# A change to a kernel

A Trainium2 kernel in Tile for eight cores. Each change is traced through the code before it is run; then its result is given, and at the end why.

## The inputs

From the reference program:

~~~python
D_MODEL = 1024
BATCH = 1
SEQ = 1024
DEPTH = 1
MIX_WIDTH = D_MODEL
HGRN_WIDTH = MIX_WIDTH // 2
HGRN_HEADS = 4
HGRN_HEAD_DIM = HGRN_WIDTH // HGRN_HEADS
CONV_WIDTH = MIX_WIDTH - HGRN_WIDTH
CONV_GROUPS = 8
CONV_K = 3
FFN_CONV_K = 3
D_FF = 2816
CHUNK = 64
EPS = 1e-6
IN_COLS = 4 * HGRN_WIDTH + 3 * CONV_WIDTH
kernel_name = "hgrn2_shortconv_parallel_hybrid"
_drawn_inputs = setup_float32
def setup_float32(seed: int = 0) -> dict:
    key = jax.random.key(0)
    ks = jax.random.split(key, 14)
    f32 = jnp.float32
    def gain(k, shape):
        return 1.0 + 0.05 * jax.random.normal(k, shape, f32)
    return {
        "x": jax.random.normal(ks[0], (BATCH, SEQ, D_MODEL), f32),
        "lb_param": jax.random.normal(ks[1], (DEPTH, HGRN_WIDTH), f32),
        "w_in": jax.random.normal(ks[2], (DEPTH, D_MODEL, IN_COLS), f32) * D_MODEL ** -0.5,
        "w_out": jax.random.normal(ks[3], (DEPTH, MIX_WIDTH, D_MODEL), f32) * MIX_WIDTH ** -0.5,
        "conv_w": jax.random.normal(ks[4], (DEPTH, CONV_K, CONV_WIDTH), f32) * CONV_K ** -0.5,
        "ffn_w_up": jax.random.normal(ks[5], (DEPTH, D_MODEL, 2 * D_FF), f32) * D_MODEL ** -0.5,
        "ffn_conv_w": jax.random.normal(ks[6], (DEPTH, FFN_CONV_K, 2 * D_FF), f32) * FFN_CONV_K ** -0.5,
        "ffn_w_down": jax.random.normal(ks[7], (DEPTH, D_FF, D_MODEL), f32) * D_FF ** -0.5,
        "hgrn_norm_g": gain(ks[8], (DEPTH, HGRN_WIDTH)),
        "pre_mix_g": gain(ks[9], (DEPTH, D_MODEL)),
        "post_mix_g": gain(ks[10], (DEPTH, D_MODEL)),
        "pre_ffn_g": gain(ks[11], (DEPTH, D_MODEL)),
        "post_ffn_g": gain(ks[12], (DEPTH, D_MODEL)),
    }
def setup_float32(seed=0):
    import zlib
    import numpy as np
    out = dict(_drawn_inputs(seed))
    spreads = {}
    factors = {'hgrn_norm_g': 2.737}
    for name, (base, spread) in spreads.items():
        noise = np.random.default_rng([zlib.crc32(name.encode()), seed]).standard_normal(out[name].shape)
        drawn = base * np.exp(spread * noise) if base else spread * noise
        out[name] = __import__('jax').numpy.asarray(drawn.astype(out[name].dtype))
    for name, factor in factors.items():
        out[name] = (out[name] * factor).astype(out[name].dtype)
    return out
def setup_inputs():
    return {k: jnp.asarray(v).astype(jnp.bfloat16) for k, v in setup_float32(0).items()}
~~~

## The kernel

This version passes the check below. Parts that the changes do not touch are left out, as marked.

~~~python
import ml_dtypes
import numpy as np
import concourse.bass as bass
from concourse import mybir
from concourse.libnrt import PhysicalAddress, get_dma_mask_from_physical, logical_to_physical_core_id
BF = mybir.dt.bfloat16
F32 = mybir.dt.float32
I32 = mybir.dt.int32
AF = mybir.ActivationFunctionType
OP = mybir.AluOpType
ENG = mybir.EngineType
EPS = 1e-6
GROUPS = [list(range(8))]
SENT = 16 * 3 + 32 + 4 + 16 + 64 + 32 + 24
LEVELS = (0, 1, 2, 4, 8, 16)
def input_shard_spec():
    return {}
def p2p(tc, cc, moves, waits=None, done=None):
    for arm in tc.SwitchCoreId([ENG.Pool], n=128):
        me, base, node = arm.logical % 8, arm.logical - arm.logical % 8, int(arm) // 128
        legs = []
        for d, dst, src, sem, n in moves(me):
            phys = logical_to_physical_core_id(base + d, node, trn_type="TRN2")
            legs.append((get_dma_mask_from_physical(arm.pa.phys, phys), phys, dst, src, sem, n))
        taken, transfers = 0, []
        for reach, phys, dst, src, sem, n in sorted(legs, key=lambda leg: bin(leg[0]).count("1")):
            free = [i for i in range(16) if (reach & ~taken) >> i & 1][:n]
            assert len(free) == n
            mask = sum(1 << i for i in free)
            taken |= mask
            to = bass.Dst(dst, rid=arm.pa.rid, pnc=PhysicalAddress.from_phys(phys).pnc, write_sem=sem.sem)
            transfers.append(bass.RemoteDMATransfer(
                dma_engine_mask=mask, srcs=[src], dsts=[to], alu_op=bass.HOSTGEN_ALU_COPY))
        if transfers:
            cc.remote_dma_fused(transfers, local_sem=done)
        for sem, inc, acquired in (waits(me) if waits else ()):
            cc.wait_inc(sem, inc, acquire=acquired, block_collective=not acquired)
def level_masks():
    s = np.arange(128)[:, None] % 32
    t = np.arange(32)[None, :]
    out = [(s == t)]
    for m in LEVELS[1:]:
        out.append((s // (2 * m) == t // (2 * m)) & (s // m % 2 == 0) & (t // m % 2 == 1))
    return np.stack(out, 1).astype(ml_dtypes.bfloat16)
def kernel(tc, ins, outs):
    nc = tc.nc
    V, S, T, G = nc.vector, nc.scalar, nc.tensor, nc.gpsimd
    x, w_in, w_out = ins["x"][0], ins["w_in"][0], ins["w_out"][0]
    w_up, w_dn = ins["ffn_w_up"][0], ins["ffn_w_down"][0]
    pid = nc.partition_id()
    q, e = pid // 2, pid % 2
    ident_d = nc.inline_tensor(np.eye(128, dtype=ml_dtypes.bfloat16), name="c_ident")
    lmask_d = nc.inline_tensor(level_masks(), name="c_lmask")
    flags = np.zeros((8, 128, 14), np.float32)
    for r in range(8):
        for j in range(3):
            flags[r, :, 2 * j:2 * j + 2] = j < r // 2
# ... lines 58 to 61 left out
    with tc.sbuf_pool(name="sb", bufs=1) as sb, tc.sbuf_pool(name="wk", bufs=2) as wk, \
            tc.sbuf_pool(name="uw", bufs=3) as uw, \
            tc.psum_pool(name="ps", bufs=7) as pp, tc.psum_pool(name="pw", bufs=1) as pw, \
            tc.manual_schedule(engines={ENG.PE, ENG.Activation, ENG.DVE, ENG.Pool, ENG.SP}):
        def psum(shape, dt=F32):
            return pp.tile(shape, dt, name="bank", tag="bank")
        bulk, depth = [], 4
        def load(out, in_, pieces=2):
            n = out.shape[1]
            pieces = min(n, pieces)
            cuts = [n * i // pieces for i in range(pieces + 1)]
            for a, b in zip(cuts, cuts[1:]):
                i = nc.sync.dma_start(out=out[:, a:b], in_=in_[:, a:b])
                if len(bulk) >= depth:
                    after(i, bulk[-depth])
                bulk.append(i)
        def after(late, early):
            tc.add_manual_dep(late.ins, early.ins.name, mybir.DependencyInfo(
                mybir.DependencyClass.Sync, mybir.DependencyReason.DATA), reason="bound the loads in flight")
        eps = sb.tile([128, 1], F32, name="eps")
        V.memset(eps[:], EPS)
        probe = sb.tile([128, 1], F32, name="probe")
        S.activation(out=probe[:], in_=eps[:], func=AF.Sqrt)
        xt = sb.tile([128, 2, 1024], BF, name="xt", tag="xt")
        xh = sb.tile([128, 1024], BF, name="xh", tag="xh")
        for t in range(2):
            nc.sync.dma_start(out=xt[:, t, :], in_=x[bass.ds(q * 256 + 128 * t, 128), :])
        ident = sb.tile([128, 128], BF, name="ident")
        S.dma_start(out=ident[:], in_=ident_d[:, :])
        S.dma_start(out=xh[0:2, :], in_=x[bass.ds((q * 256 + 1022) % 1024, 2), :])
        vrow1 = sb.tile([8, 128], BF, name="vrow1")
        S.dma_start(out=vrow1[:], in_=ins["pre_mix_g"][0].rearrange("(k p) -> k p", p=128))
        def load_cols(name, col):
            t = sb.tile([128, 8, 256], BF, name=name, tag=name)
            load(t[:], w_in[:, bass.ds(e * 256 + col, 256)].rearrange("(k p) c -> p k c", p=128))
            return t
        wf = load_cols("wf", 512)
        wq = load_cols("wq", 0)
        flag = sb.tile([128, 14], F32, name="flag")
        G.dma_start(out=flag[:], in_=flag_d[bass.ds(pid, 1), :, :].rearrange("a p f -> p (a f)"))
        vrow = sb.tile([82, 128], BF, name="vrow")
        G.dma_start(out=vrow[0:8, :], in_=ins["pre_ffn_g"][0].rearrange("(k p) -> k p", p=128))
        G.dma_start(out=vrow[8:10, :], in_=ins["hgrn_norm_g"][0, bass.ds(e * 256, 256)].rearrange("(k p) -> k p", p=128))
        wi = load_cols("wi", 1024)
        for t in range(3):
            G.dma_start(out=vrow[10 + 2 * t:12 + 2 * t, :],
                              in_=ins["conv_w"][0, t, bass.ds(e * 256, 256)].rearrange("(k p) -> k p", p=128))
        lmask = sb.tile([128, 6, 32], BF, name="lmask")
        G.dma_start(out=lmask[:], in_=lmask_d[:, :, :])
        wg = load_cols("wg", 1536)
        for t in range(3):
            for half in range(2):
                r0 = 16 + 33 * half + 11 * t
                G.dma_start(out=vrow[r0:r0 + 11, :],
                                  in_=ins["ffn_conv_w"][0, t, bass.ds(e * 1408 + 2816 * half, 1408)].rearrange("(k p) -> k p", p=128))
        xo = sb.tile([128, 2, 1024], BF, name="xo", tag="xt")
        wgc = load_cols("wgc", 2560)
        wch = load_cols("wch", 3072)
        wgb = load_cols("wgb", 2048)
        depth = 2
        wo = sb.tile([128, 8, 1024], BF, name="wo")
        for i, row in enumerate((512 + e * 256, e * 256, 768 - e * 256, 256 - e * 256)):
            load(wo[:, 2 * i:2 * i + 2, :], w_out[bass.ds(row, 256), :].rearrange("(k p) c -> p k c", p=128))
        nc.sync.dma_start(out=xo[:, 0, :], in_=x[bass.ds(pid * 128, 128), :])
        gpm = sb.tile([128, 1024], BF, name="gpm")
        load(gpm[:], ins["post_mix_g"][0:1, :].to_broadcast([128, 1024]), 1)
        depth = 3
        up = []
        for a, b in ((0, 2), (2, 4), (4, 6), (6, 8), (8, 11)):
            pair = []
            for half in range(2):
                t = sb.tile([128, 8, (b - a) * 128], BF, name=f"wu{a}_{half}")
                load(t[:], w_up[:, bass.ds(e * 1408 + 2816 * half + a * 128, (b - a) * 128)].rearrange("(k p) c -> p k c", p=128))
                pair.append(t)
            up += [(pair, i - a) for i in range(a, b)]
        wd = []
        for i, old in enumerate(("wf", "wq", "wi", "wg", "wgc", "wch")):
            t = sb.tile([128, 4, 512], BF, name=f"wd{i}", tag=old)
            a = 4 * i
            for lo, hi, base in ((0, 11, e * 1408), (11, 22, (1 - e) * 1408 - 1408)):
                j0, j1 = max(a, lo), min(a + 4, hi)
                if j0 < j1:
                    load(t[:, j0 - a:j1 - a, :], w_dn[bass.ds(base + j0 * 128, (j1 - j0) * 128), bass.ds(e * 512, 512)]
                         .rearrange("(k p) c -> p k c", p=128))
            wd.append(t)
        gpf = sb.tile([128, 1024], BF, name="gpf", tag="xh")
        load(gpf[:, 0:512], ins["post_ffn_g"][0:1, bass.ds(e * 512, 512)].to_broadcast([128, 512]), 1)
        st_tx = sb.tile([128, 130], F32, name="st_tx")
        st_rx = sb.tile([128, 4, 130], F32, name="st_rx")
        mxc = sb.tile([128, 2, 128], BF, name="mxc")
        mxh = sb.tile([128, 2, 128], BF, name="mxh")
        h2o = sb.tile([128, 8, 128], BF, name="h2o")
        h2p = sb.tile([128, 8, 128], BF, name="h2p")
        hl_tx = sb.tile([128, 16], BF, name="hl_tx")
        hl_rx = sb.tile([128, 2, 16], BF, name="hl_rx")
        xr = sb.tile([128, 2, 512], BF, name="xr")
        act = sb.tile([128, 11, 256], BF, name="act")
        act_rx = sb.tile([128, 11, 256], BF, name="act_rx")
        sy_tx = [sb.tile([128, 1], F32, name=f"sy_tx{t}") for t in range(2)]
        sy_rx = [sb.tile([128, 1], F32, name=f"sy_rx{t}") for t in range(2)]
        o_rx = [sb.tile([128, 4, 2, 512], BF, name="o_rx0"),
                sb.tile([128, 2, 4, 2, 256], BF, name="o_rx1")]
        zero_w = sb.tile([128, 512], BF, name="zero_w")
        V.memset(zero_w[:], 0.0)
        ones_w = sb.tile([128, 128], BF, name="ones_w")
        V.memset(ones_w[:], 1.0)
        suf = sb.tile([128, 2, 256], BF, name="suf")
        V.memset(suf[:, :, 255:256], 1.0)
        sc = sb.tile([128, 2, 2, 128], BF, name="sc")
        G.memset(sc[:], 0.0)
        wj = sb.tile([128, 3, 2], F32, name="wj")
        G.memset(wj[:, 2, :], 1.0)
        warm = pw.tile([128, 512], F32, name="warm")
        def spin(n):
            for _ in range(n):
                T.matmul(warm[:], lhsT=zero_w[:, 0:128], rhs=zero_w[:], start=True, stop=True)
        def rstd_act(ss, n, cols=1, name="ra"):
            r = wk.tile([128, cols], F32, name=f"{name}{cols}")[:]
            S.activation(out=r, in_=ss, func=AF.Sqrt, scale=1.0 / n, bias=eps[:])
            V.reciprocal(r, r)
            return r
        def rstd_parts(squares, n, name):
            parts = wk.tile([128, 3], F32, name=f"{name}p")
            squares(0, parts[:, 0:1])
            V.tensor_scalar(out=parts[:, 2:3], in0=parts[:, 0:1], scalar1=1.0 / n, scalar2=EPS, op0=OP.mult, op1=OP.add)
            squares(1, parts[:, 1:2])
            r = wk.tile([128, 1], F32, name=f"{name}r")[:]
            S.activation(out=r, in_=parts[:, 1:2], func=AF.Sqrt, scale=1.0 / n, bias=parts[:, 2:3])
            return r
        with tc.collective(replica_groups=GROUPS, sems=17, shared_outs=[
                st_rx[:], mxc[:], mxh[:], h2p[:], hl_rx[:], xr[:], act_rx[:], sy_rx[0][:], sy_rx[1][:], o_rx[0][:], o_rx[1][:]]) as cc:
            (sem_st, sem_mc, sem_mh, sem_h0, sem_h1, sem_hl, sem_x, sem_a0, sem_a1, sem_a2, sem_a3, sem_s0, sem_s1,
             sem_o0, sem_o1, sem_o2, sem_out) = cc.sems
            def send(moves):
                p2p(tc, cc, moves, done=sem_out)
            def swap(src, dst, sem):
                send(lambda r: [(r ^ 1, dst, src, sem, 16)])
                cc.wait_inc(sem, 16, acquire=[dst])
            spin(9)
            vps = psum([128, 8], BF)
            T.transpose(vps[:], vrow1[:], ident[0:8, 0:8])
            gmix = sb.tile([128, 8], F32, name="gmix")
            hT = sb.tile([128, 8, 260], BF, name="hT", tag="hT")
            junk = sb.tile([128, 1024], BF, name="junk")
            part = sb.tile([128, 2, 3], F32, name="part")
            rx = sb.tile([128, 2], F32, name="rx")
            sqx = wk.tile([128, 1024], BF, name="mg")
            dgx = [sb.tile([128, 128], BF, name=f"dgx{t}") for t in range(2)]
            def x_squares(t):
                S.activation(out=junk[:, 0:512], in_=xt[:, t, 0:512], func=AF.Square, accum_out=part[:, t, 0:1])
                V.scalar_tensor_tensor(out=sqx[:, 0:512], in0=xt[:, t, 512:1024], scalar=1.0, in1=xt[:, t, 512:1024], op0=OP.mult, op1=OP.mult, accum_out=part[:, t, 1:2])
                V.tensor_scalar(out=part[:, t, 2:3], in0=part[:, t, 1:2], scalar1=1.0 / 1024, scalar2=EPS, op0=OP.mult, op1=OP.add)
                S.activation(out=rx[:, t:t + 1], in_=part[:, t, 0:1], func=AF.Sqrt, scale=1.0 / 1024, bias=part[:, t, 2:3])
            def x_diag(t):
                V.reciprocal(rx[:, t:t + 1], rx[:, t:t + 1])
                V.tensor_scalar(out=dgx[t][:], in0=ident[:], scalar1=rx[:, t:t + 1], scalar2=None, op0=OP.mult)
            def x_transposes(t):
                tp = [psum([128, 4, 128]) for _ in range(2)]
                for k in range(8):
                    T.matmul(tp[k // 4][:, k % 4, :], lhsT=xt[:, t, 128 * k:128 * k + 128], rhs=dgx[t][:], start=True, stop=True)
                return tp
            def x_evac(eng, t, i, tp):
                c0 = 2 + 128 * t
                if eng is V:
                    V.tensor_tensor(out=hT[:, 4 * i:4 * i + 4, c0:c0 + 128], in0=tp[i][:],
                                    in1=gmix[:, 4 * i:4 * i + 4].unsqueeze(2).to_broadcast([128, 4, 128]), op=OP.mult)
                    return
                for k in range(4 * i, 4 * i + 4):
                    S.activation(out=hT[:, k, c0:c0 + 128], in_=tp[i][:, k - 4 * i, :], func=AF.Copy, scale=gmix[:, k:k + 1])
            tph = psum([128, 8, 2], BF)
            for k in range(8):
                T.transpose(tph[:, k, :], xh[0:2, 128 * k:128 * k + 128], ident[0:2, 0:2])
            sqh = sb.tile([128, 8, 2], BF, name="sqh")
            x_squares(0)
            S.activation(out=sqh[:], in_=tph[:], func=AF.Square)
            x_diag(0)
            V.tensor_copy(gmix[:], vps[:])
            spin(4)
            tp0 = x_transposes(0)
            x_squares(1)
            for k in range(4):
                S.activation(out=hT[:, k, 2:130], in_=tp0[0][:, k, :], func=AF.Copy, scale=gmix[:, k:k + 1])
            ssh = psum([128, 2])
            for k in range(8):
                T.matmul(ssh[:], lhsT=ones_w[:], rhs=sqh[:, k, :], start=k == 0, stop=k == 7)
            rh = wk.tile([128, 2], F32, name="rh")
            x_diag(1)
            x_evac(V, 0, 1, tp0)
            spin(2)
            tp1 = x_transposes(1)
            S.activation(out=rh[:], in_=ssh[:], func=AF.Sqrt, scale=1.0 / 1024, bias=eps[:])
            x_evac(V, 1, 0, tp1)
            x_evac(S, 1, 1, tp1)
            S.activation(out=probe[:], in_=eps[:], func=AF.Sigmoid)
            xg = sb.tile([128, 8, 2], F32, name="xg")
            P1f = sb.tile([128, 512], F32, name="P1")
            P = {1: P1f}
            P1 = P1f[:].rearrange("p (h s) -> p h s", h=2)
            K1 = sb.tile([128, 2, 256], BF, name="K1")
            def feat(w, h):
                ps = psum([128, 256])
                for k in range(8):
                    T.matmul(ps[:], lhsT=w[:, k, 128 * h:128 * h + 128], rhs=hT[:, k, 2:258], start=k == 0, stop=k == 7)
                return ps
            V.reciprocal(rh[:], rh[:])
            V.tensor_tensor(out=xg[:], in0=tph[:], in1=gmix[:].unsqueeze(2).to_broadcast([128, 8, 2]), op=OP.mult)
            V.tensor_tensor(out=hT[:, :, 0:2], in0=xg[:], in1=rh[:].unsqueeze(1).to_broadcast([128, 8, 2]), op=OP.mult)
            fps = [psum([128, 256]) for _ in range(2)]
            for t in range(2):
                for h in range(2):
                    for k in range(8):
                        T.matmul(fps[h][:, 128 * t:128 * t + 128], lhsT=wf[:, k, 128 * h:128 * h + 128], rhs=hT[:, k, 2 + 128 * t:130 + 128 * t], start=k == 0, stop=k == 7)
            for h in range(2):
                S.activation(out=P1[:, h, :], in_=fps[h][:], func=AF.Sigmoid)
            for h in range(2):
                S.activation(out=K1[:, h, :], in_=fps[h][:], func=AF.Sigmoid, scale=-1.0)
            Qz = sb.tile([128, 2, 256], BF, name="Qz")
            gz = sb.tile([128, 2, 256], BF, name="gz")
            vv = sb.tile([128, 2, 256], BF, name="vv")
            K256 = sb.tile([128, 2, 256], BF, name="K256")
            kt = sb.tile([128, 4, 128], BF, name="kt")
            def values(t):
                ps = psum([128, 256])
                for k in range(8):
                    T.matmul(ps[:], lhsT=hT[:, k, 2 + 128 * t:130 + 128 * t], rhs=wi[:, k, :], start=k == 0, stop=k == 7)
                S.activation(out=vv[:, t, :], in_=ps[:], func=AF.Copy, scale=float(128 ** -0.5))
            def suffix(h):
                V.tensor_tensor_scan(out=suf[:, h, 254::-1], data0=P1[:, h, 255:0:-1], data1=P1[:, h, 255:0:-1], initial=1.0, op0=OP.mult, op1=OP.bypass)
            K, Q = {1: K1[:]}, {0: Qz[:]}
            def siblings(m, side):
                pv = P[m][:].rearrange("p (n two) -> p n two", two=2)
                return pv[:, :, side].unsqueeze(2).to_broadcast([128, 256 // m, m])
            def block(ap, m, side):
                return ap.rearrange("p h s -> p (h s)").rearrange("p (n two m) -> p n two m", two=2, m=m)[:, :, side, :]
            def p_level(m):
                pv = P[m][:].rearrange("p (n two) -> p n two", two=2)
                P[2 * m] = sb.tile([128, 256 // m], F32, name=f"P{2 * m}")
                V.tensor_tensor(out=P[2 * m][:], in0=pv[:, :, 0], in1=pv[:, :, 1], op=OP.mult)
            def copy_on(eng, out, in_):
                if eng is S:
                    S.activation(out=out, in_=in_, func=AF.Copy)
                else:
                    eng.tensor_copy(out, in_)
            def k_level(m):
                new = sb.tile([128, 2, 256], BF, name=f"K{2 * m}")[:]
                G.tensor_tensor(out=block(new, m, 0), in0=block(K[m], m, 0), in1=siblings(m, 1), op=OP.mult)
                G.tensor_copy(block(new, m, 1), block(K[m], m, 1))
                K[2 * m] = new
            def q_level(m, cp=S):
                new = sb.tile([128, 2, 256], BF, name=f"Q{max(1, 2 * m)}")[:]
                if m == 0:
                    V.tensor_tensor(out=new, in0=Q[0], in1=P1, op=OP.mult)
                    Q[1] = new
                    return
                V.tensor_tensor(out=block(new, m, 1), in0=block(Q[m], m, 1), in1=siblings(m, 0), op=OP.mult)
                copy_on(cp, block(new, m, 0), block(Q[m], m, 0))
                Q[2 * m] = new
            def fine_scores(t):
                fine = psum([128, 6, 2, 32])
                for i, m in enumerate(LEVELS):
                    for h in range(2):
                        for b in range(0, 128, 32):
                            ts = slice(128 * t + b, 128 * t + b + 32)
                            T.matmul(fine[b:b + 32, i, h, :], lhsT=K[max(m, 1)][:, h, ts], rhs=Q[m][:, h, ts], start=True, stop=True)
                return fine
            def coarse_scores():
                coarse = psum([128, 2, 2, 128])
                for t in range(2):
                    for m in (32, 64):
                        for h in range(2):
                            for b in range(0, 128, 2 * m):
                                T.matmul(coarse[b:b + m, t, h, b + m:b + 2 * m], lhsT=K[m][:, h, 128 * t + b:128 * t + b + m],
                                         rhs=Q[m][:, h, 128 * t + b + m:128 * t + b + 2 * m], start=True, stop=True)
                return coarse
            def far_scores(coarse):
                for m in (32, 64):
                    for b in range(0, 128, 2 * m):
                        S.activation(out=sc[b:b + m, :, :, b + m:b + 2 * m], in_=coarse[b:b + m, :, :, b + m:b + 2 * m], func=AF.Copy)
            def near_scores(fine):
                lv = wk.tile([128, 6, 2, 2, 32], BF, name="lv", bufs=1)
                for t in range(2):
                    V.tensor_tensor(out=lv[:, :, t], in0=fine[t][:], in1=lmask[:].unsqueeze(2).to_broadcast([128, 6, 2, 32]), op=OP.mult)
                V.tensor_tensor(out=lv[:, 0:3], in0=lv[:, 0:3], in1=lv[:, 3:6], op=OP.add)
                V.tensor_tensor(out=lv[:, 0], in0=lv[:, 0], in1=lv[:, 1], op=OP.add)
                V.tensor_tensor(out=lv[:, 0], in0=lv[:, 0], in1=lv[:, 2], op=OP.add)
                for b in range(0, 128, 32):
                    copy_on(S if b % 64 else V, sc[b:b + 32, :, :, b:b + 32], lv[b:b + 32, 0])
            mixc = sb.tile([128, 2, 2, 128], BF, name="mixc")
            mixh = sb.tile([128, 2, 2, 128], BF, name="mixh")
            pr = sb.tile([128, 2, 258], BF, name="pr")
            taps = sb.tile([128, 6, 128], BF, name="taps")
            def conv_mm(w, c, lo):
                ps = psum([128, 258 - lo])
                for k in range(8):
                    T.matmul(ps[:], lhsT=w[:, k, 128 * c:128 * c + 128], rhs=hT[:, k, lo:258], start=k == 0, stop=k == 7)
                return ps
            def conv_taps(c):
                ps = psum([128, 256])
                for tap in range(3):
                    T.matmul(ps[:], lhsT=taps[:, 2 * tap + c, :], rhs=pr[:, c, tap:tap + 256], start=tap == 0, stop=tap == 2)
                return ps
            def heads(t, qs, sx):
                ot = psum([128, 2, 128])
                for h in range(2):
                    v = [vv[:, i, 128 * h:128 * h + 128] for i in range(2)]
                    terms = [(qs[:, h, :], sj[:, j, h, :]) for j in range(3)] + [(sc[:, t, h, :], v[t])]
                    if t:
                        terms.append((sx[:, h, :], v[0]))
                    for i, (a, b) in enumerate(terms):
                        T.matmul(ot[:, h, :], lhsT=a, rhs=b, start=i == 0, stop=i == len(terms) - 1)
                return ot
            def head_norm(ot):
                hs = sb.tile([128, 4], F32, name="hs")
                for t in range(2):
                    for h in range(2):
                        sq = wk.tile([128, 128], BF, name="sq")
                        S.activation(out=sq[:], in_=ot[t][:, h, :], func=AF.Square, accum_out=hs[:, 2 * t + h:2 * t + h + 1])
                r = rstd_act(hs[:], 128, cols=4)
                on = sb.tile([128, 2, 2, 128], BF, name="on")
                for h in range(2):
                    V.tensor_scalar(out=on[:, 0, h, :], in0=ot[0][:, h, :], scalar1=r[:, h:h + 1], scalar2=None, op0=OP.mult)
                    S.activation(out=on[:, 1, h, :], in_=ot[1][:, h, :], func=AF.Copy, scale=r[:, 2 + h:3 + h])
                return on
            def head_transposes(on):
                otp = psum([128, 2, 256], BF)
                for t in range(2):
                    for h in range(2):
                        T.transpose(otp[:, h, 128 * t:128 * t + 128], on[:, t, h, :], ident[:])
                return otp
            def halves(ap):
                return ap.rearrange("p (t s) -> p t s", t=2)
            def head_gate(otp):
                for h in range(2):
                    V.scalar_tensor_tensor(out=mixh[:, :, h, :], in0=halves(otp[:, h, :]), scalar=vec[:, 8 + h:9 + h],
                                           in1=halves(gz[:, h, :]), op0=OP.mult, op1=OP.mult)
            def deal(src, dst, sem):
                send(lambda r: [(r ^ 1, dst[:], src[:, 1 - r % 2], sem, 16)])
                cc.wait_inc(sem, 16, acquire=[dst[:]])
            def project(pair, lhs, w0, first=False, last=False):
                for c in range(2):
                    for k in range(2):
                        T.matmul(pair[c][:], lhsT=lhs(k), rhs=wo[:, w0 + k, 512 * c:512 * c + 512],
                                 start=first and k == 0, stop=last and k == 1)
            def own(mix):
                flat = mix[:].rearrange("p t c s -> p (t c s)")
                return lambda k: flat[:, bass.ds(e * 256 + 128 * k, 128)]
            def other(mx):
                return lambda k: mx[:, k, :]
            h2B = sb.tile([128, 8, 134], BF, name="h2B")
            xb = sb.tile([128, 1024], BF, name="xb")
            class mid_norm:
                def __init__(self, pair):
                    self.pair = pair
                def scale(self):
                    pair = self.pair
                    mg = wk.tile([128, 1024], BF, name="mg")
                    def mix_squares(c, out):
                        cs = slice(512 * c, 512 * c + 512)
                        S.activation(out=junk[:, cs], in_=pair[c][:], func=AF.Square, accum_out=out)
                        if c == 0:
                            V.tensor_tensor(out=mg[:, cs], in0=pair[c][:], in1=gpm[:, cs], op=OP.mult)
# ... lines 423 to 429 left out
                    def residual_squares(c, out):
                        cs = slice(512 * c, 512 * c + 512)
                        S.activation(out=junk[:, cs], in_=xb[:, cs], func=AF.Square, accum_out=out)
                    r2 = rstd_parts(residual_squares, 1024, "r2")
                    S.activation(out=probe[:], in_=eps[:], func=AF.Silu)
                    V.reciprocal(r2, r2)
                    dg = wk.tile([128, 128], BF, name="dg2")
                    V.tensor_scalar(out=dg[:], in0=ident[:], scalar1=r2, scalar2=None, op0=OP.mult)
                    return dg
            def mid_transposes(dg):
                groups = ((0, 4, V), (4, 7, S), (7, 8, V))
                for a, b, eng in groups:
                    tp = psum([128, b - a, 128])
                    for k in range(a, b):
                        T.matmul(tp[:, k - a, :], lhsT=xb[:, 128 * k:128 * k + 128], rhs=dg[:], start=True, stop=True)
                    if eng is V:
                        V.tensor_tensor(out=h2o[:, a:b, :], in0=tp[:], in1=vec[:, a:b].unsqueeze(2).to_broadcast([128, b - a, 128]), op=OP.mult)
                        continue
                    for k in range(a, b):
                        S.activation(out=h2o[:, k, :], in_=tp[:, k - a, :], func=AF.Copy, scale=vec[:, k:k + 1])
            pending = []
            NA, LAST = 4, 2
            def ffn_mm(i, rhs, n):
                pair, j = up[i]
                ps = []
                for half in range(2):
                    bank = psum([128, n])
                    for k in range(8):
                        T.matmul(bank[:], lhsT=pair[half][:, k, 128 * j:128 * j + 128], rhs=rhs[:, k, :], start=k == 0, stop=k == 7)
                    ps.append(bank)
                return ps
            def ffn_steps(i, rhs, n, outs_):
                m = n - 2
                cw = [[vec[:, 16 + 33 * half + 11 * tap + i:17 + 33 * half + 11 * tap + i] for tap in range(3)] for half in range(2)]
                st = {}
                def first():
                    ps = st["ps"] = ffn_mm(i, rhs, n)
                    u0 = st["u0"] = uw.tile([128, 2, 258], F32, name="u0")
                    S.activation(out=u0[:, 0, 0:m], in_=ps[0][:, 0:m], func=AF.Copy, scale=cw[0][0])
                    S.activation(out=u0[:, 1, 0:m], in_=ps[1][:, 0:m], func=AF.Copy, scale=cw[1][0])
                    V.scalar_tensor_tensor(out=u0[:, 0, 0:m], in0=ps[0][:, 1:m + 1], scalar=cw[0][1], in1=u0[:, 0, 0:m], op0=OP.mult, op1=OP.add)
                def second():
                    ps, u0 = st["ps"], st["u0"]
                    V.scalar_tensor_tensor(out=u0[:, 1, 0:m], in0=ps[1][:, 1:m + 1], scalar=cw[1][1], in1=u0[:, 1, 0:m], op0=OP.mult, op1=OP.add)
                    V.scalar_tensor_tensor(out=u0[:, 0, 0:m], in0=ps[0][:, 2:m + 2], scalar=cw[0][2], in1=u0[:, 0, 0:m], op0=OP.mult, op1=OP.add)
                def third():
                    ps, u0 = st["ps"], st["u0"]
                    uv = uw.tile([128, 258], BF, name="uv")
                    V.scalar_tensor_tensor(out=uv[:, 0:m], in0=ps[1][:, 2:m + 2], scalar=cw[1][2], in1=u0[:, 1, 0:m], op0=OP.mult, op1=OP.add)
                    pending.append((u0, uv, m, outs_))
                return [first, second, third]
            def ffn_finish():
                u0, uv, m, outs_ = pending.pop(0)
                sg = wk.tile([128, 258], BF, name="sg")
                S.activation(out=sg[:, 0:m], in_=u0[:, 0, 0:m], func=AF.Silu)
                for a, b, dst_ in outs_:
                    G.tensor_tensor(out=dst_, in0=sg[:, a:b], in1=uv[:, a:b], op=OP.mult)
            def ffn(i, rhs, n, outs_):
                for step in ffn_steps(i, rhs, n, outs_):
                    step()
                while len(pending) > 1:
                    ffn_finish()
            def tokens(i, tile, a, n):
                return act[:, i, bass.ds(tile * 128 + a, n)]
            def ffn_first(i):
                return ffn_steps(i, h2o, 128, [(0, 126, tokens(i, e, 2, 126))])
            suffix(0)
            k_level(1)
            suffix(1)
            for h in range(2):
                V.tensor_tensor(out=K256[:, h, :], in0=K1[:, h, :], in1=suf[:, h, :], op=OP.mult)
            p_level(1)
            k_level(2)
            p_level(2)
            k_level(4)
            p_level(4)
            k_level(8)
            for h in range(2):
                ps = feat(wq, h)
                S.activation(out=Qz[:, h, :], in_=ps[:], func=AF.Silu)
            ktp = psum([128, 4, 128], BF)
            for h in range(2):
                for t in range(2):
                    T.transpose(ktp[:, 2 * h + t, :], K256[:, h, 128 * t:128 * t + 128], ident[:])
            V.tensor_copy(kt[:], ktp[:])
            V.tensor_tensor(out=st_tx[:, 128:130].unsqueeze(2), in0=suf[:, :, 0:1], in1=P1[:, :, 0:1], op=OP.mult)
            q_level(0)
            q_level(1)
# ... lines 518 to 527 left out
            gps = [feat(wg, 0)]
            dst = psum([128, 2, 128])
            for h in range(2):
                for t in range(2):
                    T.matmul(dst[:, h, :], lhsT=kt[:, 2 * h + t, :], rhs=vv[:, t, 128 * h:128 * h + 128], start=t == 0, stop=t == 1)
            S.activation(out=st_tx[:, 0:128].bitcast(BF), in_=dst[:].rearrange("p a b -> p (a b)"), func=AF.Copy)
            send(lambda r: [(2 * j + r % 2, st_rx[:, r // 2, :], st_tx[:], sem_st, 4) for j in range(4)])
            cc.wait_inc(sem_st, 16, acquire=[st_rx[:]])
            k_level(64)
            gps.append(feat(wg, 1))
# ... lines 538 to 540 left out
            q_level(32, cp=V)
            vps2 = psum([128, 82], BF)
            T.transpose(vps2[:], vrow[:], ident[0:82, 0:82])
            vec = sb.tile([128, 82], F32, name="vec")
            pc = [conv_mm(wgc, 0, 0)]
            q_level(64, cp=V)
            for h in range(2):
                S.activation(out=gz[:, h, :], in_=gps[h][:], func=AF.Silu)
            S.activation(out=vec[:], in_=vps2[:], func=AF.Copy)
            S.activation(out=probe[:], in_=eps[:], func=AF.Sqrt)
            Qs = sb.tile([128, 2, 128], BF, name="Qs")
            for h in range(2):
                S.activation(out=Qs[:, h, :], in_=Q[128][:, h, 128:256], func=AF.Copy, scale=P[128][:, 2 * h:2 * h + 1])
            coarse = coarse_scores()
            sxp = psum([128, 2, 128])
            for h in range(2):
                T.matmul(sxp[:, h, :], lhsT=K[128][:, h, 0:128], rhs=Q[128][:, h, 128:256], start=True, stop=True)
            pj = sb.tile([128, 3, 2], F32, name="pj")
            sj = sb.tile([128, 3, 2, 128], BF, name="sj")
            G.tensor_tensor(out=pj[:], in0=st_rx[:, 0:3, 128:130], in1=flag[:, 0:6].rearrange("p (j h) -> p j h", h=2), op=OP.mult)
            G.tensor_tensor(out=pj[:], in0=pj[:], in1=flag[:, 6:12].rearrange("p (j h) -> p j h", h=2), op=OP.add)
            G.tensor_copy(wj[:, 1, :], pj[:, 2, :])
# ... lines 563 to 565 left out
            sx = sb.tile([128, 2, 128], BF, name="sx")
            S.activation(out=sx[:], in_=sxp[:], func=AF.Copy)
            near_scores(fine)
            for j in range(3):
                for h in range(2):
                    part = st_rx[:, j, 64 * h:64 * h + 64].bitcast(BF)
                    if h == 0:
                        V.tensor_scalar(out=sj[:, j, h, :], in0=part, scalar1=pj[:, j, h:h + 1], scalar2=None, op0=OP.mult)
                    else:
                        S.activation(out=sj[:, j, h, :], in_=part, func=AF.Copy, scale=pj[:, j, h:h + 1])
            pc.append(conv_mm(wgc, 1, 0))
            gc = sb.tile([128, 2, 258], BF, name="gc", tag="gc")
            for c in range(2):
                S.activation(out=gc[:, c, :], in_=pc[c][:], func=AF.Copy)
            ph = [conv_mm(wch, 0, 0)]
            ot = [heads(0, Q[128][:, :, 0:128], None), heads(1, Qs, sx)]
# ... lines 582 to 592 left out
            bb = sb.tile([128, 2, 258], BF, name="bb", tag="gc")
# ... lines 594 to 610 left out
            for i, sem in enumerate((sem_h0, sem_h1)):
                send(lambda r: [(r ^ 1, h2p[:, 4 * i:4 * i + 4], h2o[:, 4 * i:4 * i + 4], sem, 16)])
                cc.wait_inc(sem, 16, acquire=[h2p[:, 4 * i:4 * i + 4]])
            V.tensor_scalar(out=hl_tx[:].rearrange("p (k t) -> p k t", t=2), in0=h2o[:, :, 126:128], scalar1=flag[:, 13:14], scalar2=None, op0=OP.mult)
            send(lambda r: [((r + 1) % 8, hl_rx[:, 0], hl_tx[:], sem_hl, 2), ((r + 2) % 8, hl_rx[:, 1], hl_tx[:], sem_hl, 2)] if r % 2 else
                [(r, hl_rx[:, 1], hl_tx[:], sem_hl, 2), (r + 1, hl_rx[:, 0], hl_tx[:], sem_hl, 2)])
            cc.wait_inc(sem_hl, 4, acquire=[hl_rx[:]])
            h2 = sb.tile([128, 8, 260], BF, name="h2", tag="hT")
            G.tensor_copy(h2[:, :, 2:130], h2o[:])
# ... lines 620 to 629 left out
            send(lambda r: [(2 * (r // 2) + c, xr[:, r % 2], xb[:, 512 * c:512 * c + 512], sem_x, 8) for c in range(2)])
            cc.wait_inc(sem_x, 16, acquire=[xr[:]])
            def send_act(a, b, sem):
                swap(act[:, a:b, :], act_rx[:, a:b, :], sem)
# ... lines 634 to 649 left out
            def down(t):
                sources = [(act, 0), (act_rx, 11)]
                terms = [(src, k, w + k) for ks in (range(NA, 11), range(LAST), range(LAST, NA)) for src, w in sources for k in ks]
                early, late = terms[:LAST - NA], terms[LAST - NA:]
                ps = [psum([128, 256]) for _ in range(2)]
                steps = [(c, *term) for some in (early, late) for c in range(2) for term in some]
                if t:
                    steps.sort(key=lambda step: step[0])
                for c, src, k, w in steps:
                    T.matmul(ps[c][:], lhsT=src[:, k, 128 * t:128 * t + 128], rhs=wd[w // 4][:, w % 4, 256 * c:256 * c + 256],
                             start=w == NA, stop=w == 11 + NA - 1)
                return ps
            rows = outs[0][0].rearrange("(q t p) d -> t p q d", t=2, p=128)
            def last_norm(t, y, sem):
                part = sb.tile([128, 2], F32, name=f"part{t}")
                yg = wk.tile([128, 1024], BF, name="mg")
# ... lines 666 to 672 left out
                tot = sb.tile([128, 1], F32, name=f"tot{t}")
                V.tensor_tensor(out=tot[:], in0=sy_tx[t][:], in1=sy_rx[t][:], op=OP.add)
                return yg, rstd_act(tot[:], 1024)
            o_tx = [sb.tile([128, 512], BF, name=f"o_tx{t}") for t in range(2)]
            def finish(t, yg, r, a, b):
                if a == 0:
                    V.tensor_scalar(out=yg[:, 0:512], in0=yg[:, 0:512], scalar1=r, scalar2=None, op0=OP.mult)
                V.tensor_tensor(out=o_tx[t][:, a:b], in0=yg[:, a:b], in1=xr[:, t, a:b], op=OP.add)
                return o_tx[t][:, a:b]
            def to_rank0(src, dst, sem):
                send(lambda r: [(0, dst(r), src, sem, 8)] if r else [])
# ... lines 684 to 703 left out
~~~

## The check

Each version is built for the chip and then run in the instruction-level simulator with its race detector on. The run must end, and the outputs must be finite and agree with the reference within bounds. A version can fail by a data race, a semaphore race, a deadlock, NaN or inf, wrong values, a read of memory that it has not written, or a refusal by the build. The simulator fills memory that was never written with NaN and refuses most reads of bytes that still belong to an earlier tile. Tile gives a tile its slot at its first write; tiles of one tag take their slots in the order in which the code first writes them, while other ready work may be reordered; a deadlock over slots is found when the kernel is built. The race detector takes semaphore waits and drains, with what follows from them, as order. Queue order serves between TensorE's matmuls and transposes, except in the row-tile case below; on another engine it does not order a compute instruction's write after an earlier compute instruction's read, whatever the distance. It also counts as data races, when nothing orders them, two engines on one PSUM bank and 32-partition quadrant, reads included; two matmuls from different row tiles of one tiling mode into one bank and quadrant; and two Pool instructions in which different Q7 cores both read or both write the same 16 partitions, the cores being counted from each operand's start partition. A wait on an engine's compute instruction covers its earlier compute instructions. Most reads of SBUF or PSUM bytes last written under another tensor's name are refused, padding included.

## Change 1, to the kernel above

~~~diff
--- before.py
+++ after.py
@@ -11,10 +11,10 @@
 ENG = mybir.EngineType
 EPS = 1e-6
 GROUPS = [list(range(8))]
-SENT = 16 * 3 + 32 + 4 + 16 + 64 + 32 + 24
+SENT = 16 * 3 + 32 + 4 + 16 + 64 + 32 + 24 + 4
 LEVELS = (0, 1, 2, 4, 8, 16)
 def input_shard_spec():
-    return {}
+    return {"x": (None, ("core_a", "core_b"), None)}
 def p2p(tc, cc, moves, waits=None, done=None):
     for arm in tc.SwitchCoreId([ENG.Pool], n=128):
         me, base, node = arm.logical % 8, arm.logical - arm.logical % 8, int(arm) // 128
@@ -47,8 +47,6 @@
     V, S, T, G = nc.vector, nc.scalar, nc.tensor, nc.gpsimd
     x, w_in, w_out = ins["x"][0], ins["w_in"][0], ins["w_out"][0]
     w_up, w_dn = ins["ffn_w_up"][0], ins["ffn_w_down"][0]
-    pid = nc.partition_id()
-    q, e = pid // 2, pid % 2
     ident_d = nc.inline_tensor(np.eye(128, dtype=ml_dtypes.bfloat16), name="c_ident")
     lmask_d = nc.inline_tensor(level_masks(), name="c_lmask")
     flags = np.zeros((8, 128, 14), np.float32)
@@ -66,12 +64,12 @@
         def psum(shape, dt=F32):
             return pp.tile(shape, dt, name="bank", tag="bank")
         bulk, depth = [], 4
-        def load(out, in_, pieces=2):
+        def load(out, in_, pieces=2, eng=nc.sync):
             n = out.shape[1]
             pieces = min(n, pieces)
             cuts = [n * i // pieces for i in range(pieces + 1)]
             for a, b in zip(cuts, cuts[1:]):
-                i = nc.sync.dma_start(out=out[:, a:b], in_=in_[:, a:b])
+                i = eng.dma_start(out=out[:, a:b], in_=in_[:, a:b])
                 if len(bulk) >= depth:
                     after(i, bulk[-depth])
                 bulk.append(i)
@@ -83,19 +81,19 @@
         probe = sb.tile([128, 1], F32, name="probe")
         S.activation(out=probe[:], in_=eps[:], func=AF.Sqrt)
         xt = sb.tile([128, 2, 1024], BF, name="xt", tag="xt")
-        xh = sb.tile([128, 1024], BF, name="xh", tag="xh")
         for t in range(2):
-            nc.sync.dma_start(out=xt[:, t, :], in_=x[bass.ds(q * 256 + 128 * t, 128), :])
+            nc.sync.dma_start(out=xt[:, t, :], in_=x[128 * t:128 * t + 128, :])
         ident = sb.tile([128, 128], BF, name="ident")
-        S.dma_start(out=ident[:], in_=ident_d[:, :])
-        S.dma_start(out=xh[0:2, :], in_=x[bass.ds((q * 256 + 1022) % 1024, 2), :])
+        nc.sync.dma_start(out=ident[:], in_=ident_d[:, :])
         vrow1 = sb.tile([8, 128], BF, name="vrow1")
-        S.dma_start(out=vrow1[:], in_=ins["pre_mix_g"][0].rearrange("(k p) -> k p", p=128))
-        def load_cols(name, col):
+        nc.sync.dma_start(out=vrow1[:], in_=ins["pre_mix_g"][0].rearrange("(k p) -> k p", p=128))
+        pid = nc.partition_id()
+        q, e = pid // 2, pid % 2
+        def load_cols(name, col, eng=nc.sync):
             t = sb.tile([128, 8, 256], BF, name=name, tag=name)
-            load(t[:], w_in[:, bass.ds(e * 256 + col, 256)].rearrange("(k p) c -> p k c", p=128))
+            load(t[:], w_in[:, bass.ds(e * 256 + col, 256)].rearrange("(k p) c -> p k c", p=128), eng=eng)
             return t
-        wf = load_cols("wf", 512)
+        wf = load_cols("wf", 512, eng=S)
         wq = load_cols("wq", 0)
         flag = sb.tile([128, 14], F32, name="flag")
         G.dma_start(out=flag[:], in_=flag_d[bass.ds(pid, 1), :, :].rearrange("a p f -> p (a f)"))
@@ -103,17 +101,14 @@
         G.dma_start(out=vrow[0:8, :], in_=ins["pre_ffn_g"][0].rearrange("(k p) -> k p", p=128))
         G.dma_start(out=vrow[8:10, :], in_=ins["hgrn_norm_g"][0, bass.ds(e * 256, 256)].rearrange("(k p) -> k p", p=128))
         wi = load_cols("wi", 1024)
-        for t in range(3):
-            G.dma_start(out=vrow[10 + 2 * t:12 + 2 * t, :],
-                              in_=ins["conv_w"][0, t, bass.ds(e * 256, 256)].rearrange("(k p) -> k p", p=128))
+        G.dma_start(out=vrow[10:16, :].rearrange("(t k) p -> t k p", t=3),
+                    in_=ins["conv_w"][0, :, bass.ds(e * 256, 256)].rearrange("t (k p) -> t k p", p=128))
         lmask = sb.tile([128, 6, 32], BF, name="lmask")
         G.dma_start(out=lmask[:], in_=lmask_d[:, :, :])
         wg = load_cols("wg", 1536)
-        for t in range(3):
-            for half in range(2):
-                r0 = 16 + 33 * half + 11 * t
-                G.dma_start(out=vrow[r0:r0 + 11, :],
-                                  in_=ins["ffn_conv_w"][0, t, bass.ds(e * 1408 + 2816 * half, 1408)].rearrange("(k p) -> k p", p=128))
+        for half in range(2):
+            G.dma_start(out=vrow[16 + 33 * half:49 + 33 * half, :].rearrange("(t k) p -> t k p", t=3),
+                        in_=ins["ffn_conv_w"][0, :, bass.ds(e * 1408 + 2816 * half, 1408)].rearrange("t (k p) -> t k p", p=128))
         xo = sb.tile([128, 2, 1024], BF, name="xo", tag="xt")
         wgc = load_cols("wgc", 2560)
         wch = load_cols("wch", 3072)
@@ -122,7 +117,7 @@
         wo = sb.tile([128, 8, 1024], BF, name="wo")
         for i, row in enumerate((512 + e * 256, e * 256, 768 - e * 256, 256 - e * 256)):
             load(wo[:, 2 * i:2 * i + 2, :], w_out[bass.ds(row, 256), :].rearrange("(k p) c -> p k c", p=128))
-        nc.sync.dma_start(out=xo[:, 0, :], in_=x[bass.ds(pid * 128, 128), :])
+        nc.sync.dma_start(out=xo[:, 0, :], in_=x[bass.ds(e * 128, 128), :])
         gpm = sb.tile([128, 1024], BF, name="gpm")
         load(gpm[:], ins["post_mix_g"][0:1, :].to_broadcast([128, 1024]), 1)
         depth = 3
@@ -144,10 +139,12 @@
                     load(t[:, j0 - a:j1 - a, :], w_dn[bass.ds(base + j0 * 128, (j1 - j0) * 128), bass.ds(e * 512, 512)]
                          .rearrange("(k p) c -> p k c", p=128))
             wd.append(t)
-        gpf = sb.tile([128, 1024], BF, name="gpf", tag="xh")
+        gpf = sb.tile([128, 1024], BF, name="gpf")
         load(gpf[:, 0:512], ins["post_ffn_g"][0:1, bass.ds(e * 512, 512)].to_broadcast([128, 512]), 1)
         st_tx = sb.tile([128, 130], F32, name="st_tx")
         st_rx = sb.tile([128, 4, 130], F32, name="st_rx")
+        hx_tx = sb.tile([128, 16], BF, name="hx_tx")
+        hx_rx = sb.tile([128, 16], BF, name="hx_rx")
         mxc = sb.tile([128, 2, 128], BF, name="mxc")
         mxh = sb.tile([128, 2, 128], BF, name="mxh")
         h2o = sb.tile([128, 8, 128], BF, name="h2o")
@@ -168,7 +165,7 @@
         suf = sb.tile([128, 2, 256], BF, name="suf")
         V.memset(suf[:, :, 255:256], 1.0)
         sc = sb.tile([128, 2, 2, 128], BF, name="sc")
-        G.memset(sc[:], 0.0)
+        V.memset(sc[:], 0.0)
         wj = sb.tile([128, 3, 2], F32, name="wj")
         G.memset(wj[:, 2, :], 1.0)
         warm = pw.tile([128, 512], F32, name="warm")
@@ -188,16 +185,16 @@
             r = wk.tile([128, 1], F32, name=f"{name}r")[:]
             S.activation(out=r, in_=parts[:, 1:2], func=AF.Sqrt, scale=1.0 / n, bias=parts[:, 2:3])
             return r
-        with tc.collective(replica_groups=GROUPS, sems=17, shared_outs=[
-                st_rx[:], mxc[:], mxh[:], h2p[:], hl_rx[:], xr[:], act_rx[:], sy_rx[0][:], sy_rx[1][:], o_rx[0][:], o_rx[1][:]]) as cc:
-            (sem_st, sem_mc, sem_mh, sem_h0, sem_h1, sem_hl, sem_x, sem_a0, sem_a1, sem_a2, sem_a3, sem_s0, sem_s1,
+        with tc.collective(replica_groups=GROUPS, sems=18, shared_outs=[
+                hx_rx[:], st_rx[:], mxc[:], mxh[:], h2p[:], hl_rx[:], xr[:], act_rx[:], sy_rx[0][:], sy_rx[1][:], o_rx[0][:], o_rx[1][:]]) as cc:
+            (sem_hx, sem_st, sem_mc, sem_mh, sem_h0, sem_h1, sem_hl, sem_x, sem_a0, sem_a1, sem_a2, sem_a3, sem_s0, sem_s1,
              sem_o0, sem_o1, sem_o2, sem_out) = cc.sems
             def send(moves):
                 p2p(tc, cc, moves, done=sem_out)
             def swap(src, dst, sem):
                 send(lambda r: [(r ^ 1, dst, src, sem, 16)])
                 cc.wait_inc(sem, 16, acquire=[dst])
-            spin(9)
+            spin(7)
             vps = psum([128, 8], BF)
             T.transpose(vps[:], vrow1[:], ident[0:8, 0:8])
             gmix = sb.tile([128, 8], F32, name="gmix")
@@ -228,32 +225,21 @@
                     return
                 for k in range(4 * i, 4 * i + 4):
                     S.activation(out=hT[:, k, c0:c0 + 128], in_=tp[i][:, k - 4 * i, :], func=AF.Copy, scale=gmix[:, k:k + 1])
-            tph = psum([128, 8, 2], BF)
-            for k in range(8):
-                T.transpose(tph[:, k, :], xh[0:2, 128 * k:128 * k + 128], ident[0:2, 0:2])
-            sqh = sb.tile([128, 8, 2], BF, name="sqh")
-            x_squares(0)
-            S.activation(out=sqh[:], in_=tph[:], func=AF.Square)
-            x_diag(0)
+            for t in range(2):
+                x_squares(t)
+            S.activation(out=probe[:], in_=eps[:], func=AF.Sigmoid)
+            for t in range(2):
+                x_diag(t)
             V.tensor_copy(gmix[:], vps[:])
-            spin(4)
             tp0 = x_transposes(0)
-            x_squares(1)
-            for k in range(4):
-                S.activation(out=hT[:, k, 2:130], in_=tp0[0][:, k, :], func=AF.Copy, scale=gmix[:, k:k + 1])
-            ssh = psum([128, 2])
-            for k in range(8):
-                T.matmul(ssh[:], lhsT=ones_w[:], rhs=sqh[:, k, :], start=k == 0, stop=k == 7)
-            rh = wk.tile([128, 2], F32, name="rh")
-            x_diag(1)
-            x_evac(V, 0, 1, tp0)
-            spin(2)
             tp1 = x_transposes(1)
-            S.activation(out=rh[:], in_=ssh[:], func=AF.Sqrt, scale=1.0 / 1024, bias=eps[:])
+            x_evac(V, 0, 0, tp0)
+            x_evac(S, 0, 1, tp0)
             x_evac(V, 1, 0, tp1)
-            x_evac(S, 1, 1, tp1)
-            S.activation(out=probe[:], in_=eps[:], func=AF.Sigmoid)
-            xg = sb.tile([128, 8, 2], F32, name="xg")
+            x_evac(V, 1, 1, tp1)
+            G.tensor_copy(hx_tx[:].rearrange("p (k t) -> p k t", t=2), hT[:, :, 256:258])
+            send(lambda r: [((r + 2) % 8, hx_rx[:], hx_tx[:], sem_hx, 4)])
+            cc.wait_inc(sem_hx, 4, acquire=[hx_rx[:]])
             P1f = sb.tile([128, 512], F32, name="P1")
             P = {1: P1f}
             P1 = P1f[:].rearrange("p (h s) -> p h s", h=2)
@@ -263,9 +249,6 @@
                 for k in range(8):
                     T.matmul(ps[:], lhsT=w[:, k, 128 * h:128 * h + 128], rhs=hT[:, k, 2:258], start=k == 0, stop=k == 7)
                 return ps
-            V.reciprocal(rh[:], rh[:])
-            V.tensor_tensor(out=xg[:], in0=tph[:], in1=gmix[:].unsqueeze(2).to_broadcast([128, 8, 2]), op=OP.mult)
-            V.tensor_tensor(out=hT[:, :, 0:2], in0=xg[:], in1=rh[:].unsqueeze(1).to_broadcast([128, 8, 2]), op=OP.mult)
             fps = [psum([128, 256]) for _ in range(2)]
             for t in range(2):
                 for h in range(2):
@@ -502,6 +485,7 @@
             k_level(2)
             p_level(2)
             k_level(4)
+            G.tensor_copy(hT[:, :, 0:2], hx_rx[:].rearrange("p (k t) -> p k t", t=2))
             p_level(4)
             k_level(8)
             for h in range(2):
~~~

### Trace

1. The diff in order.
- `SENT` grows by 4. `input_shard_spec` splits axis 1 of x over `core_a` and `core_b`.
- `pid`, `q`, `e` move below the first loads. `load` and `load_cols` gain `eng`; `wf` goes to the Activation queue.
- `xh` goes. `xt` and `xo` index a local x. `ident` and `vrow1` move to the SP queue.
- The conv taps fill `vrow` rows 10 to 81 with three DMAs instead of nine.
- `gpf` loses tag `xh`. `hx_tx`, `hx_rx` and `sem_hx` are new (18 semaphores). `sc` is cleared on V.
- The first norm is regrouped. `tph`, `sqh`, `ssh`, `rh`, `xg` and two spins go.
- The halo of `hT` is received from another core, and Pool copies it into columns 0:2 after `k_level(4)`.

2. Is the sharded x indexed rightly? Old rows were `q * 256 + 128 * t`; new ones are `x[128 * t:128 * t + 128, :]`. With 1024 rows split four ways, a shard is 256 rows, and `q = pid // 2` names it. `xo` read `pid * 128`; now it reads `e * 128`. For pid 5, q = 2 and e = 1: 512 + 128 = 640 = 5 * 128. For pid 0 both give 0, and for pid 7, 768 + 128 = 896. The indices agree if the two axis names give four shards indexed by pid // 2. The printed code does not define the mesh, but both new indices fit exactly that split.

3. Is `pid` used before its new place? Printed uses begin with `load_cols`, after the assignment. Closures such as `own` run later. Lines 58 to 61 are left out; the printed part around them builds numpy flags with its own loop index `r`. Nothing printed uses `pid` too early.

4. Does moving `wf` upset the load chain? `wf` makes bulk entries 0 and 1, `wq` 2 and 3. With depth 4, `wi` piece 0 waits for entry 0. That dependency is Sync class, from an SP DMA to an Activation DMA issued after only the probe activation. Activation waits there on nothing that SP owes it. No cycle.

5. Does the received halo hold the right values? `x_evac` for t = 1 writes columns `c0 = 130` to 257. `hT[:, :, 256:258]` is therefore the shard's last two normalised tokens, gain included. Core r sends to `(r + 2) % 8`: core 0 to 2, 3 to 5, 7 to 1. Core 2 (q = 1) receives q = 0's tokens 254 and 255, and the old index gave (256 + 1022) % 1024 = 254. Cores 0 and 1 receive q = 3's tokens 1022 and 1023, as the old modulo did, so later treatment of that wrapped pair sees the same tokens. The rounding to bf16 matches the other columns.

6. Do the counts close? One leg with n = 4 raises `sem_hx` by 4 at the receiver, and each receiver has one sender: `wait_inc(sem_hx, 4`. The `hl` transfer pairs two legs of n = 2 with a wait of 4, so n is the increment. `sem_out` rises by 4 more, as `SENT` does. Can the mask find four engines? The `st` send already takes four disjoint engines for each of four destinations, r + 2 among them. The name tuple now has 18 entries against `sems=18`.

7. Could the wait hang? Each core's Pool copies `hx_tx`, sends, then waits. The copy needs V's two t = 1 evacuations, which need local work only. No core waits for the received halo before its own send, so the ring is not a cycle.

8. Who writes `hT[:, :, 0:2]` before it is read? `feat` reads 2:258 and `values` starts at 2. The first printed reader is `conv_mm(wgc, 0, 0)`, with lo = 0, after the Pool copy in program order. Lines 518 to 527 are left out but come after that copy too. Tile sees the write and read as a dependency across Pool and PE. Concurrent PE reads touch columns 2 to 257, disjoint bytes. `hx_rx` is in `shared_outs` and acquired before the copy.

9. Do Pool neighbours conflict? `k_level(4)`, the halo copy and `k_level(8)` all start at partition 0, so each core keeps its 16 partitions, and the halo copy reads no output of theirs. `G.tensor_copy` touches SBUF only, so the PSUM ban on Pool is respected.

10. PSUM slots: `vps`, two for `tp0`, two for `tp1`, two for `fps` make seven, and bufs is 7. PE needs both `dgx`, which V makes from `rx` after S's Sqrts; those need V's `tensor_scalar` results, issued earlier. V then evacuates `tp0[0]`, `tp1[0]`, `tp1[1]`, and S takes `tp0[1]`. All evacuations wait only on PE. Each is its own tile, and two live tiles never share a bank, so V and S do not collide.

11. Reused scratch: `sqx[:, 0:512]` and `junk` are overwritten at t = 1 by the same engines, and neither is read. `part` and `rx` have separate columns. The Sigmoid probe follows both Sqrts on S and writes `probe` only. None of the removed names has a printed use left; `ones_w` is written, and an unread tile is harmless.

12. Space: `xh` leaves 2 KiB and `gpf` takes 2 KiB; the two 32-byte `hx` tiles replace `sqh` and `xg`. No growth to speak of.

13. Does the vector-row DMA reach the intended rows? `vrow[10:16, :].rearrange("(t k) p -> t k p", t=3)` covers row 10 + 2t + k: 10, 11, then 12, 13, then 14, 15. The second form gives 16 + 33 half + 11t + k, ending at 48 and 81. Source order agrees, and all 82 rows are named before `T.transpose(vps2[:], vrow[:], ...)`.

14. Is that operand legal on the SBUF side? The middle dim k steps one whole partition. The Trainium skill's DMA page warns that such a non-leading step builds and runs but mis-addresses on trn2. Taken as written, row 11 would stay unwritten and the transpose would read it. Against that, t steps 2 rows and k counts 2 rows (11 and 11 in the other form), so both dims join into one leading step of one row, 6 or 33 partitions. The page's example, `(k p) f -> p k f`, cannot be joined. Whether the lowering joins them is not printed. The warning concerns silicon, and the check runs the simulator, so this stays an open risk and not a demonstrated failure.

15. `V.memset(sc)` is ordered with V and S writes of `sc` by Tile. All 512 columns per partition are still cleared.

16. Weighing: no printed line leaves a race, a stuck wait or a changed value. The riskiest new access is the split-partition write of `vrow`; the row map in step 13 names every row once and consecutively. If it fails, unwritten rows in that transpose would be first. For the halo, the closing line is `cc.wait_inc(sem_hx, 4, acquire=[hx_rx[:]])`. The forecast is a pass, with that DMA as the main doubt.

Verdict before the run: it passes the check (chance of passing: 62 in 100).

### Result

The version read memory that it had not written, or went out of bounds.

~~~text
concourse.bass_interp.WorkerFailure: Worker process crashed during simulation: 1 (exit code 1), 2 (exit code 1), 3 (exit code 1), 4 (exit code 1), 5 (exit code 1), 6 (exit code 1), 7 (exit code 1), 8 (exit code 1)
Worker 1 raised ValueError: vrow_137: access pattern [[256, 3], [1, 256]] at element offset 1280, with 2-byte elements, spans bytes [0, 512) of each partition, counted from the tensor's first byte there, but the tensor's bytes there are [0, 256). On trn2 a run past the end does not wrap into the next partition: it lands on whatever is allocated after the tensor in the same one. Keep the access inside the tensor, or allocate one tensor that covers the whole range
(The other workers' errors are in this exception's `raised`, and on stderr.)
~~~

## Trying a fix

Step 14 found it: k steps one partition inside t. Offset 1280 is `vrow` row 10, and `[[256, 3], [1, 256]]` joins k with p, not with t: 512 bytes against a 256-byte row. The `ffn_conv_w` destination has the same slip; each tap needs its own plain row slice.

~~~diff
--- before.py
+++ after.py
@@ -102,12 +102,15 @@
         G.dma_start(out=vrow[8:10, :], in_=ins["hgrn_norm_g"][0, bass.ds(e * 256, 256)].rearrange("(k p) -> k p", p=128))
         wi = load_cols("wi", 1024)
-        G.dma_start(out=vrow[10:16, :].rearrange("(t k) p -> t k p", t=3),
-                    in_=ins["conv_w"][0, :, bass.ds(e * 256, 256)].rearrange("t (k p) -> t k p", p=128))
+        for t in range(3):
+            G.dma_start(out=vrow[10 + 2 * t:12 + 2 * t, :],
+                        in_=ins["conv_w"][0, t, bass.ds(e * 256, 256)].rearrange("(k p) -> k p", p=128))
         lmask = sb.tile([128, 6, 32], BF, name="lmask")
         G.dma_start(out=lmask[:], in_=lmask_d[:, :, :])
         wg = load_cols("wg", 1536)
-        for half in range(2):
-            G.dma_start(out=vrow[16 + 33 * half:49 + 33 * half, :].rearrange("(t k) p -> t k p", t=3),
-                        in_=ins["ffn_conv_w"][0, :, bass.ds(e * 1408 + 2816 * half, 1408)].rearrange("t (k p) -> t k p", p=128))
+        for t in range(3):
+            for half in range(2):
+                r0 = 16 + 33 * half + 11 * t
+                G.dma_start(out=vrow[r0:r0 + 11, :],
+                            in_=ins["ffn_conv_w"][0, t, bass.ds(e * 1408 + 2816 * half, 1408)].rearrange("(k p) -> k p", p=128))
         xo = sb.tile([128, 2, 1024], BF, name="xo", tag="xt")
         wgc = load_cols("wgc", 2560)
~~~

Every destination is now 2 or 11 rows of 128 elements, with the partition in dim 0 alone, and rows 10 to 81 are each written once. The source slices give the same taps in the same order. Space and semaphore counts stay as they are; only six more DMAs go out on the Pool queue. What remains is a fault that the crash hid, in the new halo transfer or the local x. A pass is expected. Chance of passing: 84 in 100.

The patched version passed the check.

The run confirms that single-tap slices of `vrow` clear the bound; no chip run was made. The patch cures the fault and keeps the halo and the local x, but gives up merging nine DMAs into three. The `ffn_conv_w` hunk was not tested alone. "each tap needs its own plain row slice" is too strong: the rule asks only that dim 0 alone step partitions.

## Why change 1 failed

The rule is in the Trainium skill's DMA page: an SBUF access takes its partition from dim 0 alone, and later dims run on inside that partition. Before the change, each DMA named plain rows such as `vrow[r0:r0 + 11, :]`, so dim 0 stepped one row. The same page records on trn2 that an access breaking the rule lands in unrelated SBUF bytes, so the fault is not the simulator's alone.

The trace in hindsight. Step 14 went wrong, and step 13 prepared it. Step 13 read the view as flat row numbers, "10, 11, then 12, 13, then 14, 15", which is the reading that the chip does not make. Step 14 found the right rule, then set it aside: "both dims join into one leading step of one row". That a lowering would join t with k was never shown, as the step itself admits, yet the forecast leaned on it. The printed strides also let k join with p. Even unjoined, k is a non-leading dim stepping a whole partition, which the rule forbids. Setting the page's example apart because it "cannot be joined" does not help, since the warning covers any non-leading dim that steps partitions. The split of silicon from simulator was unfounded too, as the simulator enforces the bound.

Two side points were also false. Step 7 has Pool wait after its send, but `cc.wait_inc(sem_hx, 4, acquire=[hx_rx[:]])` itself holds no engine: this core's later accesses to `hx_rx`, here the `G.tensor_copy` after `k_level(4)`, wait for the count. Step 10's "All evacuations wait only on PE" leaves out `gmix`, which V writes and every evacuation reads. Neither changes the result, and the patched version passed with both places as they were.

To carry over. When several DMAs into consecutive SBUF rows are merged into one, check that the SBUF side steps partitions only in dim 0, one axis over all the rows; a `rearrange` that splits the partition axis there puts a row step in a later dim, and the blocking belongs on the DRAM side or in separate DMAs.
